# A change to a kernel

A Trainium2 kernel in raw Bass. Each change is traced through the code before it is run; then its result is given, and at the end why.

## The inputs

From the reference program:

~~~python
D_MODEL = 1024
BATCH = 1
SEQ = 512
DEPTH = 1
CHUNK = 64
CONV_DIM = D_MODEL // 2
CONV_WIDTH = 31
N_HEADS = 8
HEAD_DIM = 64
ATT_DIM = N_HEADS * HEAD_DIM
QBLOCK = 128
D_FF = ((8 * D_MODEL + 3 * 256 - 1) // (3 * 256)) * 256
EPS = 1e-6
IN_COLS = 2 * CONV_DIM + 3 * ATT_DIM + 2 * D_MODEL
MOBA_HEADS = D_MODEL // 128
MOBA_WIDTH = MOBA_HEADS * HEAD_DIM
DIFF_HEADS = D_MODEL // 256
DIFF_QK_WIDTH = DIFF_HEADS * 2 * HEAD_DIM
DIFF_VDIM = 2 * HEAD_DIM
DIFF_WIDTH = DIFF_HEADS * DIFF_VDIM
MIX_WIDTH = MOBA_WIDTH + DIFF_WIDTH
IN_WIDTH = 4 * MOBA_WIDTH + 2 * DIFF_QK_WIDTH + 2 * DIFF_WIDTH
MOBA_BLOCK = 256
MOBA_TOPK = 3
MOBA_QCHUNK = 32
DIFF_QBLOCK = 128
NORM_EPS = 1e-6
NEG_INF = -1e30
_drawn_inputs = setup_inputs
def setup_inputs(seed=0):
    out = dict(first_inputs(seed))
    for name, value in second_inputs(seed + 1).items():
        if name != "x":
            out[name + "_2"] = value
    return out
def setup_inputs(seed=0):
    import zlib
    import numpy as np
    out = dict(_drawn_inputs(seed))
    spreads = {}
    factors = {'conv_ln_b': 4.366,
     'b_conv_branch': 2.746,
     'norm_g_2': 7.524,
     'moba_q_norm_2': 8.0,
     'moba_k_norm_2': 8.0,
     'diff_q_norm_2': 8.0,
     'diff_k_norm_2': 8.0,
     'lambda_q1_2': 8.0,
     'lambda_k1_2': 6.279,
     'lambda_q2_2': 5.84,
     'lambda_k2_2': 8.0,
     'diff_subln_2': 8.0}
    for name, (base, spread) in spreads.items():
        noise = np.random.default_rng([zlib.crc32(name.encode()), seed]).standard_normal(out[name].shape)
        drawn = base * np.exp(spread * noise) if base else spread * noise
        out[name] = __import__('jax').numpy.asarray(drawn.astype(out[name].dtype))
    for name, factor in factors.items():
        out[name] = (out[name] * factor).astype(out[name].dtype)
    return out
~~~

## The kernel

This version passes the check below. Parts that the changes do not touch are left out, as marked.

~~~python
from contextlib import ExitStack
import numpy as np
import concourse.bass as bass
from concourse import mybir
F32 = mybir.dt.float32
F32R = mybir.dt.float32r
BF16 = mybir.dt.bfloat16
ALU = mybir.AluOpType
ACT = mybir.ActivationFunctionType
AX = mybir.AxisListType
P = 128
T = 512
D = 1024
KC = D // P
TB = T // P
CONV = 512
CC = CONV // P
TAPS = 31
FF = 2816
FC = FF // P
# ... lines 21 to 23 left out
UNIT = KC * P
U_GLU, U_V, U_QK, U_LO, U_STEP = 0, 8, 12, 20, 24
U_AT, U_WO, U_UP, U_DN = 40, 44, 52, 96
U_Q2, U_VG, U_W2, UNITS = 120, 136, 152, 160
DN_UNITS = 3
DN_CHUNKS = (8, 8, 6)
# ... lines 30 to 39 left out
class Steps:
    def __init__(self, eng, sem):
        self.eng, self.sem, self.base, self.k, self.i, self.per = eng, sem, 0, 0, None, 0
# ... lines 43 to 46 left out
    def wait(self, back=0):
        n = self.base + self.k - back
        self.eng.wait_ge(self.sem, n if self.i is None else self.i * self.per + n)
    def enter(self, i, per, first=0):
        self.i, self.per = i, per
        self.base += self.k - first * per
        self.first, self.k = first, 0
# ... lines 54 to 57 left out
def two_layer_block(nc, xT, vecs, wstream, outT):
    with ExitStack() as ctx:
# ... lines 60 to 70 left out
        ones = place("ones", [P, P], F32)
        ident = place("ident", [P, P], F32)
# ... lines 73 to 80 left out
        a_hi = place("a_hi", [P, KC, T], F32R)
        a_lo = place("a_lo", [P, KC, T], F32R)
        b_hi = place("b_hi", [P, KC, T], F32R)
        b_lo = place("b_lo", [P, KC, T], F32R)
        w_raw = place("w_raw", [P, 4, UNIT], F32)
        w_hi = place("w_hi", [P, 2, UNIT], F32R)
# ... lines 87 to 135 left out
        sq_m = put("sq_m", [P, KC, T], F32)
# ... lines 137 to 141 left out
        wx_hi = put("wx_hi", [P, 2, UNIT], F32R)
        wx_lo = put("wx_lo", [P, 2, UNIT], F32R)
        put = arena_map(at["b_hi"])
        wy_hi = put("wy_hi", [P, 2, UNIT], F32R)
        wy_lo = put("wy_lo", [P, 2, UNIT], F32R)
# ... lines 147 to 153 left out
        sq_f = put("sq_f", [P, KC, T], F32)
        put = arena_map()
        sq_f2 = put("sq_f2", [P, KC, T], F32)
# ... lines 157 to 198 left out
        ps = ctx.enter_context(nc.psum_tensor("ps", [P, 8, 512], F32))
# ... lines 200 to 204 left out
        hi_ready, lo_ready, units_done = sem("hi_ready"), sem("lo_ready"), sem("units_done")
# ... lines 206 to 208 left out
        sq_ready, acc_ready, stat_ready, var_ready, std_ready = (
            sem("sq_ready"), sem("acc_ready"), sem("stat_ready"), sem("var_ready"), sem("std_ready"))
# ... lines 211 to 244 left out
        def chunk(buf, j):
            if isinstance(j, int):
                return buf[:, j, :]
            return buf[:, bass.ds(j, 1), :].rearrange("p a n -> p (a n)")
# ... lines 249 to 295 left out
        def _(sp_eng):
# ... lines 297 to 309 left out
            def load(n4):
                for k in range(4):
                    sp_eng.wait_ge(lo_ready, n4 * 4 + (k - 3))
                    sp_eng.dma_start(w_raw[:, k:k + 1, :],
                                     wstream[bass.ds(n4 * 4 + k, 1)].rearrange("a p n -> p a n")
                                     ).then_inc(raw_loaded[k], 16)
            with sp_eng.Fori(1, U_WO // 4 + 1) as n4:
                load(n4)
            sp_eng.wait_ge(m1_ready, KC)
            sp_eng.dma_start(resid[:, :, :], xT).then_inc(x_again, 16)
            with sp_eng.Fori(U_WO // 4 + 1, UNITS // 4) as n4:
                load(n4)
# ... lines 322 to 326 left out
        def _(pe):
            def products(out, s_hi, s_lo, m_hi, m_lo, first=False, last=False):
                pe.matmul(out, s_hi, m_hi, start=first, stop=False, skip_group_check=True)
                pe.matmul(out, s_hi, m_lo, start=False, stop=False, skip_group_check=True)
                return pe.matmul(out, s_lo, m_hi, start=False, stop=last, skip_group_check=True)
            def unit_tile(n, slot, bank, m_hi, m_lo, chunks=KC, at_chunk=0, first=True, last=True, fresh=None, late=None, middle=None):
                pe.wait_ge(lo_ready, n + 1)
                for c in range(chunks):
# ... lines 335 to 341 left out
                    mm = products(ps[:, bank, :], w_hi[:, slot, w], w_lo[:, slot, w],
                                  m_hi[:, at_chunk + c, :], m_lo[:, at_chunk + c, :],
                                  first=first and c == 0, last=last and c == chunks - 1)
                mm.then_inc(units_done, 1)
            def four_tiles(i, u0, t0, m_hi, m_lo, fresh=None, late=None):
                for k in range(4):
# ... lines 348 to 359 stand in the diff
            def first_four(u0, t0, m_hi, m_lo, x_hi, x_lo, fresh):
                def weights(k, c):
                    w = slice(c * P, (c + 1) * P)
                    return (w_hi[:, k, w], w_lo[:, k, w]) if k < 2 else (x_hi[:, k - 2, w], x_lo[:, k - 2, w])
                def piece(k, c):
                    mm = products(ps[:, FIRST_BANKS[k], :], *weights(k, c), m_hi[:, c, :], m_lo[:, c, :],
                                  first=c == 0, last=c == KC - 1)
                    if c == KC - 1:
                        mm.then_inc(units_done, 1)
                pe.wait_ge(tile_drained, CREDIT + t0)
                for c in range(KC):
# ... lines 371 to 377 stand in the diff
                        piece(k, c)
# ... lines 379 to 385 stand in the diff
                    pe.wait_ge(lo_ready, u0 + u + 1)
                    for kk in range(2):
                        c = 2 * u + kk
                        for b in range(TB):
                            tok = slice(b * P, (b + 1) * P)
                            w = slice(kk * 512, (kk + 1) * 512)
                            mm = products(ps[:, b, :], a_hi[:, c, tok], a_lo[:, c, tok],
                                          w_hi[:, u % 2, w], w_lo[:, u % 2, w], first=c == 0, last=c == KC - 1)
                    mm.then_inc(units_done, 1)
            pe.wait_ge(consts, CONSTS)
            for c in range(KC):
# ... lines 397 to 400 left out
                mm = products(ps[:, 0, :], w_hi[:, 0, w], w_lo[:, 0, w], a_hi[:, c, :], a_lo[:, c, :],
                              first=c == 0, last=c == KC - 1)
            mm.then_inc(units_done, 1)
            for k in range(1, 4):
                if k == 3:
                    spread(r_exp0, 0)
                unit_tile(k, k % 2, k, a_hi, a_lo, middle=(lambda: total(sq_x, 1)) if k == 2 else None)
            for n in range(4, 8):
                pe.wait_ge(tile_drained, CREDIT + (n - 3 if n < 6 else 1))
                unit_tile(n, n % 2, GLU_BANKS[n], a_hi, a_lo)
            pe.wait_ge(tile_drained, CREDIT + 6)
            token_tiles(U_V)
            def scores(h):
# ... lines 414 to 416 left out
                for j in (0, 1, 3, 2):
                    o = Z_COL[j]
                    key = slice(j * P, (j + 1) * P)
                    products(z[:, o:o + (TB - j) * P], k_hi[rows, key], k_lo[rows, key], q_hi[rows, j * P:T], q_lo[rows, j * P:T],
                             first=j != 3)
# ... lines 422 to 463 left out
            def half_tile(n, side, bank, m_hi, m_lo, at_chunk, chunks=range(CC)):
                for c in chunks:
                    w = slice((side * CC + c) * P, (side * CC + c + 1) * P)
                    mm = products(ps[:, bank, :], w_hi[:, n % 2, w], w_lo[:, n % 2, w], m_hi[:, at_chunk + c, :], m_lo[:, at_chunk + c, :],
                                  first=c == 0, last=c == CC - 1)
                return mm
            def conv_unit(i):
                n = gate_unit(12 + i) + 1
                pe.wait_ge(lo_ready, n + 1)
# ... lines 473 to 476 left out
                half_tile(n, 1, 0, c_hi, c_lo, 0).then_inc(units_done, 1)
# ... lines 478 to 483 left out
            def conv_square_sum():
                pe.wait_ge(att_drained, 1)
                for c in range(CC):
                    pe.wait_ge(sq_ready, KC + c + 1)
# ... lines 488 to 495 left out
            for g in range(4):
                pe.wait_ge(tile_drained, CREDIT + (T_QK + 6, T_QK + 7, T_QK + 8, T_G + 2)[g])
                unit_tile(U_LO + g, g % 2, LO_BANKS[g], a_hi, a_lo)
# ... lines 499 to 518 left out
            for u in range(4):
                n = U_AT + u
                pe.wait_ge(lo_ready, n + 1)
                if u == 0:
                    for side in range(2):
                        half_tile(n, side, AT_BANKS[side], b_hi, b_lo, CC, range(CC - 1))
                    pe.wait_ge(att_drained, HEADS)
                if u == 3:
                    pe.wait_ge(split_lo, KC + CC + 1)
                chunks = range(CC - 1, CC) if u == 0 else range(CC)
                half_tile(n, 0, AT_BANKS[2 * u], b_hi, b_lo, CC, chunks).then_inc(att_tiles, 1)
# ... lines 530 to 537 stand in the diff
            first_four(U_UP, T_UP, b_hi, b_lo, wx_hi, wx_lo, 2 * KC + CC)
            total(sq_m, 3)
            unit_tile(U_UP + 4, 0, 0, b_hi, b_lo)
            spread(r_exp2, 2)
            unit_tile(U_UP + 5, 1, 1, b_hi, b_lo)
            for k in (2, 3):
                pe.wait_ge(tile_drained, 4 + T_UP + k + 1)
                unit_tile(U_UP + 4 + k, k % 2, k, b_hi, b_lo)
            with pe.Fori(2, FC // 2) as i:
                four_tiles(i, U_UP, T_UP, b_hi, b_lo)
            pe.wait_ge(split_lo, 3 * KC + CC + 16)
            with pe.Fori(0, 2) as i:
                for k in range(4):
                    pe.wait_ge(tile_drained, i * 4 + (T_DN + k + 1))
                    for r in range(DN_UNITS):
                        if k == 0 and r == 2:
                            pe.wait_ge(split_lo, 3 * KC + CC + FC)
# ... lines 555 to 562 stand in the diff
            x2 = 3 * KC + CC + FC
            first_four(U_Q2, T_Q2, a_hi, a_lo, wy_hi, wy_lo, x2)
            total(sq_f2, 5)
            unit_tile(U_Q2 + 4, 0, 0, a_hi, a_lo)
            spread(r_exp3, 4)
            unit_tile(U_Q2 + 5, 1, 1, a_hi, a_lo)
            for k in (2, 3):
                pe.wait_ge(tile_drained, 4 + T_Q2 + k + 1)
                unit_tile(U_Q2 + 4 + k, k % 2, k, a_hi, a_lo)
            def query_half(u, half):
                n, bank = U_Q2 + u, 0 if u % 2 else 7
                if half == 0:
                    pe.wait_ge(tile_drained, CREDIT + T_Q2 + (u - 1 if u > 9 else 8))
                    pe.wait_ge(row_copied, 3)
                    pe.wait_ge(lo_ready, n + 1)
                for k in range(4 * half, 4 * half + 4):
                    w = slice(k * P, (k + 1) * P)
                    mm = products(ps[:, bank, :], w_hi[:, n % 2, w], w_lo[:, n % 2, w], a_hi[:, k, :], a_lo[:, k, :],
                                  first=k == 0, last=k == KC - 1)
                if half:
                    mm.then_inc(units_done, 1)
# ... lines 584 to 586 left out
            def square_sums(first, last):
                for u in range(first, last):
# ... lines 589 to 594 left out
                    pe.matmul(out, sel, sq_high(u), start=u % KC == 0, stop=False, skip_group_check=True)
                    mm = pe.matmul(out, sel, sq_lo[:, u % KC, :], start=False, stop=u % KC == KC - 1, skip_group_check=True)
# ... lines 597 to 609 left out
            def value_half(c, half):
# ... lines 611 to 613 left out
                if half == 0:
# ... lines 615 to 620 left out
                    pe.wait_ge(lo_ready, n + 1)
                for k in range(4 * half, 4 * half + 4):
                    w = slice(k * P, (k + 1) * P)
                    mm = products(ps[:, v_bank(c), :], w_hi[:, n % 2, w], w_lo[:, n % 2, w], a_hi[:, k, :], a_lo[:, k, :],
                                  first=k == 0, last=k == KC - 1)
                if half:
                    mm.then_inc(units_done, 1)
# ... lines 628 to 704 left out
            def gate_half(c, half):
# ... lines 706 to 708 left out
                if half == 0:
# ... lines 710 to 713 left out
                    pe.wait_ge(lo_ready, n + 1)
                for k in range(4 * half, 4 * half + 4):
                    w = slice(k * P, (k + 1) * P)
                    mm = products(ps[:, GATE_BANK, :], w_hi[:, n % 2, w], w_lo[:, n % 2, w], a_hi[:, k, :], a_lo[:, k, :],
                                  first=k == 0)
                if half:
                    mm.then_inc(units_done, 1)
# ... lines 721 to 730 left out
            def out_chunks(t, first, last):
                high, low = (wo_hi[t - 2], wo_lo[t - 2]) if t in (2, 3) else (w_hi[:, t % 2, :], w_lo[:, t % 2, :])
                if first == 0:
                    pe.wait_ge(lo_ready, U_W2 + t + 1)
                for n in range(first, last):
# ... lines 736 to 738 left out
                    mm = products(ps[:, W2_BANKS[t], :], high[:, w], low[:, w], b_hi[:, j, :], b_lo[:, j, :],
                                  first=n == 0, last=n == KC - 1)
                if last == KC:
                    mm.then_inc(units_done, 1)
# ... lines 743 to 826 left out
        def _(act):
            A = Steps(act, act_step)
            def split_weights(n4, k, width=UNIT):
                act.wait_ge(raw_loaded[k], (n4 + 1) * 16)
                if not (isinstance(n4, int) and n4 * 4 + k < 2):
                    act.wait_ge(units_done, n4 * 4 + (k - 1))
                act.activation(w_hi[:, k % 2, 0:width], w_raw[:, k, 0:width], ACT.Copy).then_inc(hi_ready, 1)
            def ahead(n4, k, width=UNIT):
                split_weights(n4 if k < 2 else n4 + 1, (k + 2) % 4, width)
# ... lines 836 to 838 left out
            def split_first(u, k, hi):
                act.wait_ge(raw_loaded[k], (u // 4 + 1) * 16)
                act.activation(hi, w_raw[:, k, :], ACT.Copy).then_inc(hi_ready, 1)
            def split_next(u, k):
                act.wait_ge(raw_loaded[k], (u // 4 + 2) * 16)
                act.wait_ge(units_done, u + k + 1)
                act.activation(w_hi[:, k, :], w_raw[:, k, :], ACT.Copy).then_inc(hi_ready, 1)
            def row(q, dst):
                act.wait_ge(row_ready, q + 1)
                act.activation(dst[:, :], ps[:, 7, :], ACT.Copy).then_inc(row_copied, 1)
            act.preload_act_table(ACT.Sqrt)
            act.wait_ge(gain_loaded, 16)
            for c in range(KC):
                act.wait_ge(x_loaded[c], 16)
                act.activation(a_hi[:, c, :], resid[:, c, :], ACT.Copy, scale=col("g_mix_pre", c)).then_inc(split_hi, 1)
                if c == 0:
                    act.wait_ge(half_loaded, 16)
                    act.activation(w_hi[:, 0, 0:UNIT // 2], w_raw[:, 0, 0:UNIT // 2], ACT.Copy).then_inc(half_hi, 1)
                if c == 2:
                    act.wait_ge(raw_loaded[0], 16)
                    act.activation(w_hi[:, 0, UNIT // 2:], w_raw[:, 0, UNIT // 2:], ACT.Copy).then_inc(half_hi, 1)
            split_weights(0, 1)
            for c in range(KC):
                act.activation(sq_x[:, c, :], resid[:, c, :], ACT.Square).then_inc(sq_ready, 1)
# ... lines 863 to 880 left out
            def split_unit(n):
                split_weights(n // 4, n % 4)
# ... lines 883 to 914 left out
            def head_out(h):
                rows = slice(64 * (h % 2), 64 * (h % 2) + 64)
                act.wait_ge(av_ready, h + 1)
                act.activation(b_hi[rows, CC + h // 2, :], ps[rows, 7, :], ACT.Copy).then_inc(att_hi_done, 1)
# ... lines 919 to 927 left out
            def conv_squares():
                act.wait_ge(stage_lo, 4)
                for c in range(CC):
                    act.wait_ge(conv_y, c + 1)
                    act.activation(LN_SQ[c], conv_acc[:, c, :], ACT.Square).then_inc(sq_ready, 1)
# ... lines 933 to 966 left out
            for h in range(1, HEADS):
# ... lines 968 to 1005 left out
                split_unit(U_STEP + 2 * h + 3)
# ... lines 1007 to 1013 left out
            for t in range(KC):
                if t % 2 == 0:
                    split_unit(U_AT + 2 + t // 2)
                act.wait_ge(x_new, t + 1)
                act.activation(a_hi[:, t, :], ps[:, AT_BANKS[t], :], ACT.Copy).then_inc(split_hi, 1)
# ... lines 1019 to 1038 stand in the diff
            row(2, scale_row)
            def up_pair(i, kk):
                act.wait_ge(tile_drained, i * 4 + (CREDIT + T_UP + 2 * kk + 1))
                act.activation(up_s[:, kk, :], up_g[:, kk, :], ACT.Silu).then_inc(sig_ready, 1)
                act.wait_ge(x_new, i * 2 + (2 * KC + kk + 1))
                act.activation(chunk(h_hi, i * 2 + kk), up_h[:, kk, :], ACT.Copy).then_inc(split_hi, 1)
            ahead(U_UP // 4 + 1, 0)
            up_pair(0, 0)
            ahead(U_UP // 4 + 1, 1)
            up_pair(0, 1)
            up_pair(1, 0)
            ahead(U_UP // 4 + 1, 2)
            ahead(U_UP // 4 + 1, 3)
            up_pair(1, 1)
            with act.Fori(2, FC // 2) as i:
                for kk in range(2):
                    ahead(i + U_UP // 4, 2 * kk)
# ... lines 1056 to 1070 stand in the diff
            row(4, scale_row)
            def square_q(u):
                act.wait_ge(tile_drained, CREDIT + T_Q2 + u + 1)
                if u >= KC:
                    act.wait_ge(ssq_ready, 1)
                y = y_qk[:, y_of(u), :]
                act.activation(sq_high(u), y, ACT.Square)
                act.activation(sq_q[:, u % KC, :], y, ACT.Square).then_inc(sq2_hi, 1)
            def split_out(t):
                n, k = U_W2 + t, t % 4
                act.wait_ge(raw_loaded[k], (n // 4 + 1) * 16)
                if t >= 4:
                    act.wait_ge(units_done, n - 3 if t < 6 else n - 1)
                dst = wo_hi[t - 2][:, :] if t < 4 else w_hi[:, k % 2, :]
                act.activation(dst, w_raw[:, k, :], ACT.Copy).then_inc(hi_ready, 1)
# ... lines 1086 to 1141 left out
            def square_out(c):
                act.wait_ge(raw_copied, c // 2 + 1)
                act.activation(d_sq[:, :], att2[:, 0, :], ACT.Square).then_inc(dsq_ready, 1)
# ... lines 1145 to 1149 left out
            def high_mixed(c):
# ... lines 1151 to 1154 left out
                act.activation(b_hi[:, chunk_of(c), :], att2[:, c % 2, :], ACT.Copy).then_inc(split_hi, 1)
# ... lines 1156 to 1245 left out
        def _(dve):
# ... lines 1247 to 1258 left out
            def newton(y, v, t):
# ... lines 1260 to 1263 left out
                V.do(ts(t, t, -0.5, ALU.mult, 1.5, ALU.add))
# ... lines 1265 to 1267 left out
            def norm(q, count, r_exp):
                var, t, r = (ps[:, 6, n * TB:(n + 1) * TB] for n in (1, 2, 3))
                y = ncol[:, 1, :]
                dve.wait_ge(stat_ready, q + 1)
                ts(var, ps[:, 6, 0:TB], 1.0 / count, ALU.mult, EPS, ALU.add).then_inc(var_ready, 1)
# ... lines 1273 to 1278 left out
                V.wait()
                V.do(dve.scalar_tensor_tensor(out=r, in0=t, scalar=1.5, in1=y, op0=ALU.add, op1=ALU.mult))
                V.wait()
                dve.tensor_copy(r_exp[:, :, :], r.rearrange("p (b o) -> p b o", o=1).to_broadcast([P, TB, P])
                                ).then_inc(rexp_ready, 1)
# ... lines 1284 to 1293 stand in the diff
                dve.wait_ge(half_hi, n + 1)
                low(w_lo[:, 0, w], w_raw[:, 0, w], w_hi[:, 0, w]).then_inc(half_lo, 1)
            for c in range(KC):
                dve.wait_ge(split_hi, c + 1)
                low_scaled(a_lo[:, c, :], resid[:, c, :], col("g_mix_pre", c), a_hi[:, c, :]).then_inc(split_lo, 1)
                if c in (0, 2):
                    half_low(c // 2)
            for c in range(1, KC):
                add_square(sq_x, 0, c)
            norm(0, D, r_exp0)
            dve.wait_ge(row_copied, 1)
            def drain(dst, t, u, bank):
                dve.wait_ge(units_done, u + 1)
                tt(dst, ps[:, bank, :], scale_row[:, :], ALU.mult).then_inc(tile_drained, 1)
            dve.wait_ge(consts, CONSTS)
            dve.wait_ge(vec_loaded, 16)
            def some_taps(first, last):
                for n in range(first, last):
# ... lines 1312 to 1314 left out
                    acc = conv_acc[:, c, :]
                    if k == 0:
                        V.wait()
                        V.do(ts(part, src, w, ALU.mult, col("conv_b", c), ALU.add))
                    elif k == 1:
                        V.do(ts(part, src, w, ALU.mult))
                    else:
                        V.wait(back=1)
                        V.do(dve.scalar_tensor_tensor(out=acc if k == TAPS - 1 else part, in0=src, scalar=w, in1=part,
                                                      op0=ALU.mult, op1=ALU.add))
# ... lines 1325 to 1327 left out
            def glu_drain(n):
                dst = glu_b if n % 2 else glu_a
                drain(dst[:, n // 2 % 2, :], n, n, GLU_BANKS[n])
# ... lines 1331 to 1333 left out
            def qk_drain(n):
                dst = k_raw if n % 2 else q_raw
                drain(dst[:, n // 2, :], None, U_QK + n, QK_BANKS[n % 2])
            def gate_drain(g):
                dst = g_lo8[:, g, :] if g < KC else g_hi8[:, g - KC, :]
                drain(dst, None, gate_unit(g), LO_BANKS[g] if g < 4 else 0)
# ... lines 1340 to 1347 left out
            def softplus(h):
# ... lines 1349 to 1351 left out
                dve.scalar_tensor_tensor(out=sp[:, :], in0=z_of(h), scalar=0.0, in1=soft[:, :],
                                         op0=ALU.max, op1=ALU.add).then_inc(sp_ready, 1)
# ... lines 1354 to 1356 left out
            def head_low(h):
                rows = slice(64 * (h % 2), 64 * (h % 2) + 64)
                dve.wait_ge(att_hi_done, h + 1)
                low(b_lo[rows, CC + h // 2, :], ps[rows, 7, :], b_hi[rows, CC + h // 2, :]).then_inc(att_drained, 1)
            def centre():
                dve.wait_ge(mean_ready, 1)
                for c in range(CC):
                    dve.scalar_tensor_tensor(out=conv_acc[:, c, :], in0=ps[:, 0, :], scalar=-1.0 / CONV, in1=conv_acc[:, c, :],
                                             op0=ALU.mult, op1=ALU.add).then_inc(conv_y, 1)
            def conv_variance():
                dve.wait_ge(mean_ready, 2)
                ts(ln_v, ps[:, 7, :], 1.0 / CONV, ALU.mult, EPS, ALU.add).then_inc(ln_var, 1)
# ... lines 1369 to 1379 left out
            def conv_silu(c):
                dve.wait_ge(conv_sig, c + 1)
                dve.scalar_tensor_tensor(out=conv_acc[:, c, :], in0=conv_acc[:, c, :], scalar=col("ln_b", c), in1=CONV_E[c],
                                         op0=ALU.add, op1=ALU.mult).then_inc(conv_act, 1)
# ... lines 1384 to 1386 left out
            def lambda_sums():
# ... lines 1388 to 1390 left out
                dve.tensor_reduce(small[:, 0:2], lam_prod[:, :, :], AX.X, ALU.add).then_inc(lam_sum, 1)
            def conv_drain(t):
                if t % 2 == 0:
                    dve.wait_ge(conv_tiles, t // 2 + 1)
                else:
                    dve.wait_ge(units_done, gate_unit(12 + t // 2) + 2)
                dve.wait_ge(sig_ready, CC + t + 1)
                dve.scalar_tensor_tensor(out=m1_of(t), in0=ps[:, 0 if t % 2 else 7, :], scalar=col("b_branch", t), in1=g_lo8[:, t, :],
                                         op0=ALU.add, op1=ALU.mult).then_inc(m1_ready, 1)
# ... lines 1400 to 1410 left out
            for b in range(TB):
                dve.wait_ge(units_done, U_V + 4)
# ... lines 1413 to 1469 left out
            def att_merge(t):
# ... lines 1471 to 1473 left out
                else:
                    dve.wait_ge(units_done, U_AT + t // 2 + 1)
# ... lines 1476 to 1478 left out
                tt(x, x, m1_of(t), ALU.add).then_inc(x_new, 1)
            def att_low(t):
                dve.wait_ge(split_hi, KC + CC + t + 1)
                low(a_lo[:, t, :], ps[:, AT_BANKS[t], :], a_hi[:, t, :]).then_inc(split_lo, 1)
            for t in range(KC):
                att_merge(t)
                if t:
                    att_low(t - 1)
            att_low(KC - 1)
# ... lines 1488 to 1495 stand in the diff
                dve.wait_ge(row_ready, q + 1)
                dve.wait_ge(tile_drained, CREDIT + (T_UP if q == 1 else T_Q2))
                def lows(c):
                    dve.wait_ge(split_hi, n_hi + c + 1)
                    low_scaled(dst_lo[:, c, :], resid[:, c, :], col(gain_next, c), dst_hi[:, c, :]).then_inc(split_lo, 1)
                for c in range(KC):
                    V.do(tt(src[:, c, :], src[:, c, :], ps[:, 7, :], ALU.mult))
                    V.wait()
                    dve.scalar_tensor_tensor(out=resid[:, c, :], in0=src[:, c, :], scalar=col(gain_post, c),
                                             in1=resid[:, c, :], op0=ALU.mult, op1=ALU.add).then_inc(x_new, 1)
                    if c:
                        lows(c - 1)
                lows(KC - 1)
                for c in range(1, KC):
                    add_square(sq, n_sq, c)
                norm(q + 1, D, r_exp)
                dve.wait_ge(row_copied, (q + 1) // 2 + 1)
            copy_tiles(mix, sq_m, KC + CC)
            dve.wait_ge(x_again, 16)
            new_residual(1, mix, sq_m, 2 * KC + CC, "g_mix_post", "g_ffn_pre", b_hi, b_lo, 2 * KC + CC, r_exp2)
            def up_pairs(i, banks):
                for kk in range(2):
                    j = i * 2 + kk
                    drain(up_g[:, kk, :], None, i * 4 + (U_UP + 2 * kk), banks[2 * kk])
                    drain(up_u[:, kk, :], None, i * 4 + (U_UP + 2 * kk + 1), banks[2 * kk + 1])
# ... lines 1521 to 1524 left out
                    low(chunk(h_lo, j), up_h[:, kk, :], chunk(h_hi, j)).then_inc(split_lo, 1)
            up_pairs(0, FIRST_BANKS)
            with dve.Fori(1, FC // 2) as i:
# ... lines 1528 to 1537 left out
            for k in range(4):
                drain(y_qk[:, y_of(k), :], None, U_Q2 + k, FIRST_BANKS[k])
            def query_drain(u):
                bank = u % 4 if u < KC else 0 if u % 2 else 7
                drain(y_qk[:, y_of(u), :], None, U_Q2 + u, bank)
            def row_variance(n):
                dve.wait_ge(ssq_ready, n + 1)
                ts(ps[0:32, ROWS_V[n], :], ps[0:32, ROWS_U[n], :], 1.0 / 64, ALU.mult, EPS, ALU.add).then_inc(rows_var, 1)
# ... lines 1546 to 1564 left out
            def value_drain(c):
                if c >= KC:
                    return
                dve.wait_ge(units_done, v_unit(c) + 1)
# ... lines 1569 to 1649 left out
            def gate2_drain(c):
                if c >= KC:
                    return
                dve.wait_ge(units_done, g_unit(c) + 1)
# ... lines 1654 to 1675 left out
            def root(c):
# ... lines 1677 to 1684 left out
                dve.scalar_tensor_tensor(out=att2[:, 0, :], in0=d_sq[:, :], scalar=1.5, in1=d_y[:, :],
                                         op0=ALU.add, op1=ALU.mult).then_inc(d_final, 1)
# ... lines 1687 to 1747 left out
            for t in range(KC):
                dve.wait_ge(units_done, U_W2 + t + 1)
                tt(out_sb[:, t, :], ps[:, W2_BANKS[t], :], resid[:, t, :], ALU.add).then_inc(out_ready, 1)
        @block.gpsimd
        def _(pool):
            def low_weights(n4, k, width=UNIT):
                pool.wait_ge(hi_ready, n4 * 4 + (k + 1))
                pool.tensor_tensor(w_lo[:, k % 2, 0:width], w_raw[:, k, 0:width], w_hi[:, k % 2, 0:width].bitcast(F32),
                                   ALU.subtract).then_inc(lo_ready, 1)
            def ahead(n4, k, width=UNIT):
                low_weights(n4 if k < 2 else n4 + 1, (k + 2) % 4, width)
            pool.memset(ones[:, :], 1.0).then_inc(consts, 1)
            pool.memset(ident[:, :], 0.0).then_inc(consts, 1)
# ... lines 1761 to 1786 left out
            pool.sem_inc(lo_ready, 1)
# ... lines 1788 to 1791 left out
            def low_unit(n):
                low_weights(n // 4, n % 4)
# ... lines 1794 to 1799 left out
            def conv_clamp(c):
                pool.wait_ge(conv_y, CC + c + 1)
                pool.tensor_scalar(CONV_E[c], conv_acc[:, c, :], col("ln_b", c), -80.0, ALU.add, ALU.max).then_inc(conv_clamped, 1)
            for n in (18, 19, 20):
                low_unit(n)
            soft_low(0)
            for n in (21, 22, 23):
                low_unit(n)
            clamp(0)
            low_unit(24)
            clamp(1)
            low_unit(25)
            clamp(2)
            low_unit(26)
            clamp(3)
            low_unit(27)
            soft_low(1)
            for h in range(1, HEADS):
# ... lines 1818 to 1823 left out
                low_unit(U_STEP + 2 * h + 2)
                if h == 2:
                    conv_clamp(2)
                    conv_clamp(3)
                if h + 1 < HEADS:
                    soft_low(h + 1)
                low_unit(U_STEP + 2 * h + 3)
# ... lines 1831 to 1843 stand in the diff
            for r in range(4):
                ahead(U_DN // 4, r, DN_CHUNKS[(r + 2) % 3] * P)
            pool.memset(sel_f[:, :, :], 0.0).then_inc(pool_step, 1)
            ahead(U_DN // 4 + 1, 0, DN_CHUNKS[0] * P)
            pool.wait_ge(pool_step, 1)
            pool.affine_select(out=sel_f[:, :, :].rearrange("p j (h f) -> p j h f", h=2),
                               in_=sel_f[:, :, :].rearrange("p j (h f) -> p j h f", h=2),
                               compare_op=ALU.not_equal, fill=1.0, base=0, pattern=[[-2, 16], [-1, 2], [0, 64]],
                               channel_multiplier=1).then_inc(pool_step, 1)
# ... lines 1853 to 1864 stand in the diff
            pool.memset(rows_lo[:, :].bitcast(F32), 0.0).then_inc(rows_zeroed, 1)
            pool.wait_ge(dist_ready, 1)
            pool.affine_select(out=dist[:, :], in_=dist[:, :], compare_op=ALU.is_ge, fill=NEG, base=T - P,
                               pattern=[[-1, T]], channel_multiplier=1).then_inc(dist_ready, 1)
            def square_low(u):
# ... lines 1870 to 1873 left out
            def hold():
                held.wait()
                held.do(pool.tensor_tensor(small[:, 28:29], small[:, 26:27], small[:, 27:28], ALU.add))
            def low_of(out, in0, high):
                return pool.tensor_tensor(out, in0, high.bitcast(F32), ALU.subtract)
            def stage_qk(c):
# ... lines 1880 to 1882 left out
                for n, (dst, src, hi) in enumerate(((q2_lo, j, q2_hi), (k2_lo, KC + j, k2_hi))):
                    pool.wait_ge(qk2_hi, 2 * c + n + 1)
                    hold()
                    low_of(dst[:, :], y_qk[:, src, :], hi[:, :]).then_inc(qk2_lo, 1)
# ... lines 1887 to 1898 left out
            def mixed_low(c):
                j = chunk_of(c)
                pool.wait_ge(split_hi, 4 * KC + CC + FC + c + 1)
                hold()
                low_of(b_lo[:, j, :], att2[:, c % 2, :], b_hi[:, j, :]).then_inc(mixed_ready, 1)
            held.do(pool.memset(small[:, 26:28], 0.0))
            def low_out(t):
                n, k = U_W2 + t, t % 4
                hi, lo = (wo_hi[t - 2][:, :], wo_lo[t - 2][:, :]) if t in (2, 3) else (w_hi[:, k % 2, :], w_lo[:, k % 2, :])
                pool.wait_ge(hi_ready, n + 1)
                pool.tensor_tensor(lo, w_raw[:, k, :], hi.bitcast(F32), ALU.subtract).then_inc(lo_ready, 1)
# ... lines 1910 to 1949 left out
            for c in range(0, KC - 2, 2):
# ... lines 1951 to 1960 left out
                if c + 5 < KC:
                    low_unit(v_unit(c + 5))
                gate_clamp(c + 3)
                mixed_low(c + 1)
                if c + 4 < KC - 1:
                    low_unit(g_unit(c + 4))
# ... lines 1967 to 1977 left out
def _stream(w_in, w_conv_branch, w_att_branch, w_out, w_up, w_down, w_in_2, w_out_2):
# ... lines 1979 to 1988 left out
    g = list(t[20:36])
    tc, ta = tiles(w_conv_branch), tiles(w_att_branch)
    cb = [np.concatenate([tc[2 * i], tc[2 * i + 1]], axis=1) for i in range(4)]
    ab = [np.concatenate([ta[2 * i], ta[2 * i + 1]], axis=1) for i in range(4)]
# ... lines 1993 to 2006 stand in the diff
    w2 = list(tiles(w_out_2))
    units = glu + v + qk + g + ab + wo + up + dn + q2 + vg2 + w2
    assert len(units) == UNITS
    return np.ascontiguousarray(np.stack(units))
# ... lines 2011 to 2036 left out
~~~

## The check

Each version is built for the chip and then run in the instruction-level simulator with its race detector on. The run must end, and the outputs must be finite and agree with the reference within bounds. A version can fail by a data race, a semaphore race, a deadlock, NaN or inf, wrong values, a read of memory that it has not written, or a refusal by the build. The simulator fills memory that was never written with NaN and refuses most reads of bytes that still belong to an earlier tile.

## Change 1, to the kernel above

~~~diff
--- before.py
+++ after.py
@@ -348,12 +348,15 @@
                     pe.wait_ge(tile_drained, i * 4 + (t0 + k + 1))
                     unit_tile(i * 4 + (u0 + k), k % 2, k, m_hi, m_lo, fresh=fresh if k == 0 else None,
                               late=late if k == 0 else None)
+            def total_part(sq, c, first, last):
+                for b in range(TB):
+                    mm = pe.matmul(ps[:, 6, b:b + 1], sq[:, c, b * P:(b + 1) * P], ones[:, 0:1],
+                                   start=first and b == 0, stop=last, skip_group_check=True)
+                if last:
+                    mm.then_inc(stat_ready, 1)
             def total(acc, n):
                 pe.wait_ge(acc_ready, n)
-                for b in range(TB):
-                    mm = pe.matmul(ps[:, 6, b:b + 1], acc[:, 0, b * P:(b + 1) * P], ones[:, 0:1],
-                                   start=b == 0, stop=True, skip_group_check=True)
-                mm.then_inc(stat_ready, 1)
+                total_part(acc, 0, True, True)
             def extra(count, src):
                 for _ in range(count):
                     pe.matmul(ps[:, 5, :], tri[:, :], src, start=True, stop=True, skip_group_check=True)
@@ -371,7 +374,7 @@
                     pe.wait_ge(split_lo, fresh + c + 1)
                     for k in range(4 if c < 5 else 2):
                         if c == 0:
-                            pe.wait_ge(lo_ready, u0 + k + 1)
+                            pe.wait_ge(lo_ready, u0 + (k + 2) % 4 + 1)
                         piece(k, c)
                 for k in (2, 3):
                     for c in range(5, KC):
@@ -379,7 +382,7 @@
             def spread(r_exp, q):
                 pe.wait_ge(rexp_ready, q + 1)
                 for b in range(TB):
-                    mm = pe.matmul(ps[:, 7, b * P:(b + 1) * P], r_exp[:, b, :], ident[:, :], start=True, stop=True)
+                    mm = pe.transpose(ps[:, 7, b * P:(b + 1) * P], r_exp[:, b, :], ident[:, :])
                 mm.then_inc(row_ready, 1)
             def token_tiles(u0):
                 for u in range(4):
@@ -530,8 +533,11 @@
                 half_tile(n, 1, AT_BANKS[2 * u + 1], b_hi, b_lo, CC, chunks).then_inc(units_done, 1)
             with pe.Fori(0, 2) as i:
                 four_tiles(i, U_WO, T_WO, a_hi, a_lo, fresh=KC + CC)
+            pe.wait_ge(acc_ready, 2)
+            total_part(sq_m, 0, True, False)
             extra(4, a_hi[:, 0, :])
-            total(sq_m, 2)
+            pe.wait_ge(sq_ready, 2 * KC + CC)
+            total_part(sq_m, KC - 1, False, True)
             extra(6, a_hi[:, 0, :])
             spread(r_exp2, 1)
             extra(15, a_hi[:, 0, :])
@@ -555,8 +561,11 @@
                         m = DN_UNITS * k + r
                         unit_tile(i * 12 + (U_DN + m), m % 2, k, h_hi, h_lo, chunks=DN_CHUNKS[r],
                                   at_chunk=8 * r, first=r == 0, last=r == DN_UNITS - 1)
+            pe.wait_ge(acc_ready, 4)
+            total_part(sq_f, 0, True, False)
             extra(4, h_hi[:, 12, :])
-            total(sq_f, 4)
+            pe.wait_ge(sq_ready, 4 * KC + CC)
+            total_part(sq_f, KC - 1, False, True)
             extra(6, h_hi[:, 12, :])
             spread(r_exp3, 3)
             extra(15, h_hi[:, 12, :])
@@ -1019,20 +1028,22 @@
                 if t + 2 < KC:
                     high_gate(t + 2)
             act.preload_act_table(ACT.Sqrt)
-            with act.Fori(0, 2) as i:
-                for k in range(4):
-                    act.wait_ge(units_done, i * 4 + (U_WO + k + 1))
-                    act.activation(chunk(sq_m, i * 4 + k), ps[:, k, :], ACT.Square).then_inc(sq_ready, 1)
-                    ahead(i + U_WO // 4, k)
-            def new_residual(q, n_new, dst, gain, sq, later):
+            for j in range(KC):
+                act.wait_ge(units_done, U_WO + j + 1)
+                act.activation(sq_m[:, j, :], ps[:, j % 4, :], ACT.Square).then_inc(sq_ready, 1)
+                if j < 6:
+                    split_unit(U_WO + j + 2)
+                if j in (4, 5):
+                    split_first(U_UP, j - 4, wx_hi[:, j - 4, :])
+                if j >= 6:
+                    split_unit(U_UP + j - 4)
+            def new_residual(q, n_new, dst, gain, sq):
                 std(q)
-                for u, k, hi in later:
-                    split_first(u, k, hi)
                 for c in range(KC):
                     act.wait_ge(x_new, n_new + c + 1)
                     act.activation(dst[:, c, :], resid[:, c, :], ACT.Copy, scale=col(gain, c)).then_inc(split_hi, 1)
                     act.activation(sq[:, c, :], resid[:, c, :], ACT.Square).then_inc(sq_ready, 1)
-            new_residual(1, KC, b_hi, "g_ffn_pre", sq_m, ((U_UP, 2, wx_hi[:, 0, :]), (U_UP, 3, wx_hi[:, 1, :])))
+            new_residual(1, KC, b_hi, "g_ffn_pre", sq_m)
             split_next(U_UP, 0)
             split_next(U_UP, 1)
             std(2)
@@ -1056,15 +1067,19 @@
                     ahead(i + U_UP // 4, 2 * kk + 1)
                     up_pair(i, kk)
             act.preload_act_table(ACT.Sqrt)
-            with act.Fori(0, 2) as i:
-                for k in range(4):
-                    for r in range(DN_UNITS):
-                        m = DN_UNITS * k + r
-                        if r == 2:
-                            act.wait_ge(units_done, i * 12 + (U_DN + m + 1))
-                            act.activation(chunk(sq_f, i * 4 + k), ps[:, k, :], ACT.Square).then_inc(sq_ready, 1)
-                        ahead(i * 3 + (U_DN // 4 + m // 4), m % 4, DN_CHUNKS[(r + 2) % 3] * P)
-            new_residual(3, 2 * KC + FC, a_hi, "g_2", sq_f2, ((U_Q2, 2, wy_hi[:, 0, :]), (U_Q2, 3, wy_hi[:, 1, :])))
+            for j in range(KC):
+                for r in range(DN_UNITS):
+                    m = DN_UNITS * j + r
+                    if r == 2:
+                        act.wait_ge(units_done, U_DN + m + 1)
+                        act.activation(sq_f[:, j, :], ps[:, j % 4, :], ACT.Square).then_inc(sq_ready, 1)
+                    if m < 22:
+                        ahead(U_DN // 4 + m // 4, m % 4, DN_CHUNKS[(r + 2) % 3] * P)
+                    if m in (19, 20):
+                        split_first(U_Q2, m - 19, wy_hi[:, m - 19, :])
+                    if m >= 22:
+                        split_unit(U_Q2 + m - 20)
+            new_residual(3, 2 * KC + FC, a_hi, "g_2", sq_f2)
             split_next(U_Q2, 0)
             split_next(U_Q2, 1)
             std(4)
@@ -1284,10 +1299,10 @@
                 if q in (0, 4):
                     dve.tensor_copy(ncol[:, 2, :], r)
             dve.sem_inc(tile_drained, CREDIT)
-            def add_square(sq, n_sq, c):
+            def add_square(sq, n_sq, c, last=KC - 1):
                 dve.wait_ge(sq_ready, n_sq + c + 1)
                 V.wait()
-                add = V.do if c < KC - 1 else (lambda x: x.then_inc(acc_ready, 1))
+                add = V.do if c < last else (lambda x: x.then_inc(acc_ready, 1))
                 add(tt(sq[:, 0, :], sq[:, 0, :], sq[:, c, :], ALU.add))
             def half_low(n):
                 w = slice(n * UNIT // 2, (n + 1) * UNIT // 2)
@@ -1488,8 +1503,8 @@
             def copy_tiles(dst, sq, n_sq):
                 for j in range(KC):
                     dve.wait_ge(sq_ready, n_sq + j + 1)
-                    if j:
-                        add_square(sq, n_sq, j)
+                    if 0 < j < KC - 1:
+                        add_square(sq, n_sq, j, last=KC - 2)
                     dve.tensor_copy(dst[:, j, :], ps[:, j % 4, :]).then_inc(tile_drained, 1)
             def new_residual(q, src, sq, n_sq, gain_post, gain_next, dst_hi, dst_lo, n_hi, r_exp):
                 norm(q, D, r_exp)
@@ -1831,13 +1846,12 @@
             def low_first(u, k, hi, lo):
                 pool.wait_ge(hi_ready, u + k + 1)
                 pool.tensor_tensor(lo, w_raw[:, k, :], hi.bitcast(F32), ALU.subtract).then_inc(lo_ready, 1)
-            with pool.Fori(U_AT // 4, U_UP // 4) as n4:
-                for k in range(4):
-                    ahead(n4, k)
-            for k in (2, 3):
-                low_first(U_UP, k, wx_hi[:, k - 2, :], wx_lo[:, k - 2, :])
-            for k in (2, 3):
-                ahead(U_UP // 4, k)
+            for n in range(U_AT + 2, U_UP):
+                low_unit(n)
+            for k in (0, 1):
+                low_first(U_UP, k, wx_hi[:, k, :], wx_lo[:, k, :])
+            for n in range(U_UP + 2, U_UP + 6):
+                low_unit(n)
             with pool.Fori(U_UP // 4 + 1, U_DN // 4) as n4:
                 for k in range(4):
                     ahead(n4, k)
@@ -1853,12 +1867,12 @@
             ahead(U_DN // 4 + 1, 1, DN_CHUNKS[1] * P)
             pool.wait_ge(pool_step, 2)
             pool.tensor_copy(sel_t[:, :, :], sel_f[:, :, :]).then_inc(sel_ready, 1)
-            for m in range(6, 6 * 4):
+            for m in range(6, 22):
                 ahead(U_DN // 4 + m // 4, m % 4, DN_CHUNKS[(m + 2) % 3] * P)
-            for k in (2, 3):
-                low_first(U_Q2, k, wy_hi[:, k - 2, :], wy_lo[:, k - 2, :])
-            for k in (2, 3):
-                ahead(U_Q2 // 4, k)
+            for k in (0, 1):
+                low_first(U_Q2, k, wy_hi[:, k, :], wy_lo[:, k, :])
+            for n in range(U_Q2 + 2, U_Q2 + 6):
+                low_unit(n)
             pool.iota(dist[:, :], pattern=[[1, T]], base=P - T, channel_multiplier=-1,
                       allow_small_or_imprecise_dtypes=True).then_inc(dist_ready, 1)
             pool.memset(rows_hi[:, :].bitcast(F32), 0.0).then_inc(rows_zeroed, 1)
@@ -1993,14 +2007,14 @@
     g = g[:12] + [x for i in range(4) for x in (g[12 + i], cb[i])]
     wo = list(tiles(w_out))
     tu = tiles(w_up)
-    up = [tu[x] for j in range(FC) for x in (j, FC + j)]
+    up = [tu[x] for j in (1, 0, *range(2, FC)) for x in (j, FC + j)]
     dn = []
     for x in tiles(w_down):
         padded = np.zeros((P, DN_UNITS * UNIT), x.dtype)
         padded[:, :FC * P] = x
         dn += [padded[:, n * UNIT:(n + 1) * UNIT] for n in range(DN_UNITS)]
     t2 = tiles(w_in_2)
-    q2 = [t2[x] for base in (16, 20, 0, 4) for x in range(base, base + 4)]
+    q2 = [t2[x] for x in (18, 19, 16, 17, *range(20, 24), *range(8))]
     v2 = [t2[x] for i in range(4) for x in (24 + i, 8 + i)]
     g2 = [t2[x] for i in range(4) for x in (28 + i, 12 + i)]
     vg2 = v2[0:2] + g2[0:1] + [x for i in range(2, KC) for x in (v2[i], g2[i - 1])] + g2[7:8]
~~~

### Trace

1. Hunks in order.
 - `total` is split into `total_part(sq, c, first, last)`: bank 6 columns 0 to 3, `stat_ready`.
 - `first_four` waits `lo_ready` for `u0 + (k + 2) % 4 + 1`.
 - `spread` uses `pe.transpose` into bank 7.
 - After the `U_WO` and `U_DN` tiles, the sum is `total_part(.., 0, True, False)`, extras, then `total_part(.., KC - 1, False, True)` on `sq_m` / `sq_f`, waiting `acc_ready` 2 / 4 and `sq_ready`.
 - ACT unrolls the `U_WO` loop; the splits are `split_unit` and `split_first` into `wx_hi`; `new_residual` loses `later`.
 - ACT does the same for `U_DN`, with `wy_hi`.
 - DVE `add_square` gains `last`; `copy_tiles` stops adding at chunk 6.
 - Pool follows the new order with `low_unit` and `low_first`, both times.
 - `_stream` permutes the first four units of `up` and of `q2`.

2. `total_part`. Does splitting the group lose a partial sum? The first call starts with `start=first and b == 0`, clearing bank 6's bits; columns 1 to 3 then find clear bits and overwrite. The second call has `start=False` throughout, so it adds onto set bits. Between the calls PE issues only `extra`, which writes bank 5 (`ps[:, 5, :]`). The Trainium skill's PSUM page gives the zero region as one bank by the written quadrants, so bank 5 does not disturb bank 6. The sums come out as before.

3. Counts for those sums. `copy_tiles` now runs `add_square` for j = 1..6 with `last=KC - 2`. At c = 6 it increments `acc_ready` rather than `V`, so `acc_ready` still rises once per norm, and 2 is reached here. Chunk 7 is read raw, behind `sq_ready >= 2 * KC + CC` = 20. The squares are `sq_x` 8, conv 4, `sq_m` 8, total 20. For `sq_f` the total is 36, after 8 more from `new_residual`, and `4 * KC + CC` = 36. Both agree.

4. `spread`. The matmul gave `r_exp.T @ ident`; the transpose computes `in.T @ identity`, the same product. The bank 7 target is `ps`, F32. The declaration of `r_exp` is left out, but it was already a matmul operand beside the F32 `ident`. Nothing here shows a different result.

5. Weight order. `up` now begins `tu[1], tu[FC+1], tu[0], tu[FC]`. Pieces 0 and 1 read `w_hi[:, 0]` and `w_hi[:, 1]`; pieces 2 and 3 read `wx_hi`. ACT puts units 52 and 53 in `wx_hi` (`split_first(U_UP, j - 4, ..)`) and units 54 and 55 in `w_hi` slots 0 and 1 (54 % 4 = 2, slot 0; 55 % 4 = 3, slot 1). So piece 0 multiplies `tu[0]`, piece 1 `tu[FC]`, piece 2 `tu[1]`, piece 3 `tu[FC+1]`, as the drains expect. The wait for k = 0 is `lo_ready >= 55`, k = 1 is 56, k = 2 is 53, k = 3 is 54: each names its own unit. `q2` with `18, 19, 16, 17` works out the same way.

6. Pool order. The new sequence is 42..51 by `low_unit`, 52 and 53 by `low_first`, 54..57 by `low_unit`. `low_unit(n)` waits `hi_ready >= n + 1`. ACT's sequence is 42..45 from the attention loop, then j = 0: 46, j = 1: 47, .., j = 4: 50 then 52, j = 5: 51 then 53.

7. That last pair needs a correction of order: at j = 4 ACT issues 50 and then 52 before 51. Does Pool's count mislead it? ACT's increments are 50, 52, 51, 53, whereas Pool waits 52 for unit 51. `hi_ready` reaches 52 when unit 52's high half is written, before unit 51's is. So Pool's `low_unit(51)` may read `w_hi[:, 1]` while ACT's write for 51 is not ordered ahead of it. ACT's split of 51 follows `act.wait_ge(units_done, U_WO + 6)` at j = 5. Pool may thus subtract against the old contents of slot 1: a real hazard on its face.

8. Check of step 7 against indices: j < 6 gives `split_unit(U_WO + j + 2)`, so j = 4 is unit 44 + 6 = 50 and j = 5 is 51; `if j in (4, 5)` follows in the same trip. The order 50, 52, 51, 53 stands, and `hi_ready` is a plain count. Pool's `low_unit(51)` reads `w_raw[:, 3]` and `w_hi[:, 1]` once the count is 52. Nothing else orders it after ACT's write of 51. The DN half has a similar shape: m = 19 issues `ahead` for unit 96 + 21 = 117 then 120; m = 20 issues 118 then 121; m = 21 issues 119. Pool's order is ..117, 118, 119, 120, 121.

9. ACT's new `w_hi` waits. `split_weights` holds `act.wait_ge(units_done, n4 * 4 + (k - 1))`, that is n - 1 for unit n. Trip j = 0: unit 46 waits 45, already met by `units_done >= U_WO + 1` = 45. Trip j = 5: unit 51 waits 50, also met. Trip j = 6: `split_unit(U_UP + 2)` is unit 54, n4 = 13, k = 2, and waits `units_done >= 53`.

10. Who raises `units_done` to 53? The `U_WO` tiles end at 52: j = 7 waits `U_WO + 8` = 52 for the last tile, and drains wait `u + 1`, so the count follows the unit index. After that PE runs `total_part`, `extra`, `spread`, then `first_four`; the 53rd increment is piece 0 at c = 7. Before piece (0, 0) PE waits `lo_ready >= 55`.

11. `lo_ready` 55 needs Pool's `low_unit(54)`, which waits `hi_ready >= 55`, which ACT raises only after the split of 54, held on `units_done >= 53`. The ring is ACT on PE, PE on Pool, Pool on ACT. It closes even sooner: ACT's j = 7 square sits behind the stuck wait, so PE also stops at `sq_ready >= 20` before the second `total_part`. The former code split 52 and 53 here, waiting 51 and 52; `split_first` took 54 and 55 without that wait. The increment of 53 has no other printed source.

12. The same fault repeats at `split_unit(U_Q2 + m - 20)`: m = 22 gives unit 122, waiting 121, while the `U_DN` tiles end at 120.

13. Weighing. The hang of steps 9 to 11 comes on every schedule: ACT cannot pass `split_unit(54)`. The misordering of step 7 lies slightly earlier in the stream and could show first as a race on `w_hi[:, 1]` between ACT's write of 51 and Pool's read: the count lets Pool through at 52, after ACT's unit 52 split. Whether the detector reports that depends on whether Pool gets to `low_unit(51)` before ACT finishes 51. ACT's split of 51 waits for tile 49, and Pool has a whole tile of time to reach it, so that race is likely too. It competes with the hang; the hang is the certain one on all schedules, and the run cannot end. The forecast is a deadlock, with a data race on `w_hi` as the second possibility.

Verdict before the run: it deadlocks (chance of passing: 3 in 100).

### Result

The version failed with a data race.

~~~text
RaceCondition: Single-core race (core 0)
WRITE(w_lo_65) without proper synchronization with prior op READ(w_lo_65) which is PE instruction #1579, but this WRITE is only synchronized with PE instructions through #1576.
Prior Instruction I-1947 :  PE Matmult out=[dt.float32@ps_set+512:[[4096, 128], [1, 512]]] in=[dt.float32r@a_hi_59_set:[[4096, 128], [1, 512]], dt.float32r@w_lo_65_set+1024:[[2048, 128], [1, 128]]] start_tensor_calc=False stop_tensor_calc=False tile_size=(128, 128) tile_position=(0, 0) 
Current Instruction I-7477 :  PL TensorTensor wait:S[hi_ready]>=52 out=[dt.float32r@w_lo_65_set+1024:[[2048, 128], [1, 1024]]] in=[dt.float32@w_raw_63_set+3072:[[4096, 128], [1, 1024]], dt.float32@w_hi_64_set+1024:[[2048, 128], [1, 1024]]] op=AluOpType.subtract  update:S[lo_ready]++1
~~~

## Trying a fix

Step 7: Pool's write is unit 51's (`w_raw` offset 3072, slot 1, `hi_ready` 52, raised by unit 52); the read in #1579 is tile 49's. Step 8 names the `U_DN` twin. Repair: index order, plus slot-reuse waits of 51/52 and 119/120, curing steps 9 and 12.

~~~diff
--- before.py
+++ after.py
@@ -1034,8 +1034,8 @@
                 if j < 6:
                     split_unit(U_WO + j + 2)
-                if j in (4, 5):
-                    split_first(U_UP, j - 4, wx_hi[:, j - 4, :])
+                if j in (5, 6):
+                    split_first(U_UP, j - 5, wx_hi[:, j - 5, :])
                 if j >= 6:
-                    split_unit(U_UP + j - 4)
+                    split_first(U_UP, j - 4, w_hi[:, j - 6, :])
             def new_residual(q, n_new, dst, gain, sq):
                 std(q)
@@ -1076,8 +1076,9 @@
                     if m < 22:
                         ahead(U_DN // 4 + m // 4, m % 4, DN_CHUNKS[(r + 2) % 3] * P)
-                    if m in (19, 20):
-                        split_first(U_Q2, m - 19, wy_hi[:, m - 19, :])
+                    if m in (21, 22):
+                        split_first(U_Q2, m - 21, wy_hi[:, m - 21, :])
                     if m >= 22:
-                        split_unit(U_Q2 + m - 20)
+                        act.wait_ge(units_done, U_DN + m + 1)
+                        split_first(U_Q2, m - 20, w_hi[:, m - 22, :])
             new_residual(3, 2 * KC + FC, a_hi, "g_2", sq_f2)
             split_next(U_Q2, 0)
~~~

ACT now raises `hi_ready` for 51, 52, 53, 54, 55 and for 119 to 123 in Pool's order. Units 54 and 55 follow the square's waits of 51 and 52, which free slots 0 and 1; units 122 and 123 wait 119 and 120. None of these counts needs a `first_four` product, so the rings open. The main risk is the left-out placement of `wx_hi` and `wx_lo`, now written while the `U_WO` tiles run. Chance of passing: 80 in 100.

The patched version passed the check.

The pass confirms index order in both loops together with the shorter slot waits; no run tested either hunk or the hang alone, and the patched version was not run on a chip. It cures the fault. Units 52 and 53 are split one trip later, 120 and 121 two units later, still in the loops over the tiles. The forecast's risk over `wx_hi` and `wx_lo` guessed at left-out lines and did not appear.

## Why change 1 failed

One count stands for one fixed order; that rule comes from the code. Before the change, ACT split in index order, in these loops each split into `w_hi` behind `units_done`, so Pool's wait also carried the release of `w_lo`.

A chip is exposed too: the engines run independently and order only through semaphores, says the Trainium skill's architecture page. Pool can overwrite weights in use and subtract a stale `w_hi[:, 1]`.

The trace in hindsight. Step 13 went wrong. It called the race "likely too", left it as the second possibility, and put "the hang is the certain one on all schedules" first. It assumed that the report hangs on whether Pool arrives early; the message judges what the wait proves, and `hi_ready >= 52` proves nothing past tile 48. Unit 51 also comes before the stuck `split_unit(54)` in trip j = 6, so the race was due first.

Steps 7 and 8 asked only about Pool's reads of `w_hi[:, 1]` and `w_raw[:, 3]`. They missed the write of `w_lo[:, 1]` against PE's tile 49, guarded only through ACT's `units_done` wait.

The hang of steps 9 to 12 holds by the printed counts (54 waits for 53, 122 for 121), though no run showed it. The patched version lacks it, since `split_first` into `w_hi` drops those waits.

To carry over. When a change reorders a producer whose consumer waits on a plain count, list both orders and, for each count, name which increment reaches it and which other engines' waits it carries. A count met by the wrong item can drop the guard on buffer reuse as well as on the data, and it may be met before a later hang.
